# Retention output stage: normalised heads are transposed later, behind a following matmul group on the tensor engine

A Trainium2 kernel in Tile, reviewed for correctness before it was run.

## The reference

~~~python
import math
import jax, jax.numpy as jnp
from jax import lax
import numpy as np
D_MODEL = 1024
BATCH = 1
SEQ = 1024
DEPTH = 1
EXPAND = 2
D_MIX = EXPAND * D_MODEL
RET_WIDTH = D_MIX // 2
MLA_WIDTH = D_MIX - RET_WIDTH
RET_V_DIM = 128
RET_QK_DIM = 64
RET_HEADS = RET_WIDTH // RET_V_DIM
MLA_V = 128
MLA_NOPE = 64
MLA_ROPE = 32
MLA_HEADS = MLA_WIDTH // MLA_V
Q_LORA = 384
KV_LORA = 256
CHUNK = 128
Q_BLOCK = 128
ROPE_BASE = 10000.0
EPS = 1e-6
SPLIT_SIZES = (
    RET_HEADS * RET_QK_DIM,
    RET_HEADS * RET_QK_DIM,
    RET_WIDTH,
    RET_WIDTH,
    Q_LORA,
    KV_LORA,
    MLA_ROPE,
    MLA_WIDTH,
)
D_IN = sum(SPLIT_SIZES)
kernel_name = "hybrid_retention_mla_block"
def rms_norm(x, w):
    xf = x.astype(jnp.float32)
    y = xf * lax.rsqrt(jnp.mean(xf * xf, axis=-1, keepdims=True) + EPS)
    return (y * w.astype(jnp.float32)).astype(x.dtype)
def rope(x, positions):
    d = x.shape[-1]
    inv_freq = ROPE_BASE ** (-jnp.arange(0, d, 2, dtype=jnp.float32) / d)
    ang = positions.astype(jnp.float32)[:, :, None] * inv_freq
    if x.ndim == 4:
        ang = ang[:, :, None, :]
    cos, sin = jnp.cos(ang), jnp.sin(ang)
    xf = x.astype(jnp.float32)
    x1, x2 = xf[..., : d // 2], xf[..., d // 2:]
    return jnp.concatenate([x1 * cos - x2 * sin, x2 * cos + x1 * sin], axis=-1).astype(x.dtype)
def split_cols(t, sizes):
    out, off = [], 0
    for s in sizes:
        out.append(t[..., off:off + s])
        off += s
    return out
def retention_dir(q, k, v, log_gamma, include_diag):
    B, H, S, dk = q.shape
    dv = v.shape[-1]
    n = S // CHUNK
    qc = q.reshape(B, H, n, CHUNK, dk)
    kc = k.reshape(B, H, n, CHUNK, dk)
    vc = v.reshape(B, H, n, CHUNK, dv)
    idx = jnp.arange(CHUNK, dtype=jnp.float32)
    diff = idx[:, None] - idx[None, :]
    mask = diff >= 0 if include_diag else diff > 0
    lg = log_gamma[:, None, None]
    decay_intra = jnp.where(mask[None], jnp.exp(lg * jnp.maximum(diff, 0.0)[None]), 0.0)
    scores = jnp.einsum('bhnik,bhnjk->bhnij', qc, kc) * decay_intra[None, :, None]
    intra = jnp.einsum('bhnij,bhnjv->bhniv', scores, vc)
    k_decay = jnp.exp(log_gamma[:, None] * (CHUNK - 1 - idx)[None])
    kv_chunk = jnp.einsum('bhnjk,bhnjv->bhnkv', kc * k_decay[None, :, None, :, None], vc)
    chunk_decay = jnp.exp(log_gamma * CHUNK)[None, :, None, None]
    def step(state, kv):
        return state * chunk_decay + kv, state
    init = jnp.zeros((B, H, dk, dv), jnp.float32)
    _, states = lax.scan(step, init, jnp.moveaxis(kv_chunk, 2, 0))
    states = jnp.moveaxis(states, 0, 2)
    q_decay = jnp.exp(log_gamma[:, None] * (idx + 1.0)[None])
    cross = jnp.einsum('bhnik,bhnkv->bhniv', qc * q_decay[None, :, None, :, None], states)
    return (intra + cross).reshape(B, H, S, dv)
def setup_inputs(seed: int = 0) -> dict:
    key = jax.random.key(seed)
    ks = jax.random.split(key, 24)
    f32 = jnp.float32
    def nrm(k, shape, scale):
        return jax.random.normal(k, shape, f32) * scale
    def gain(k, shape):
        return 1.0 + 0.02 * jax.random.normal(k, shape, f32)
    x = jax.random.normal(ks[0], (BATCH, SEQ, D_MODEL), f32)
    c = jax.random.normal(ks[1], (BATCH, D_MODEL), f32)
    offsets = jax.random.randint(ks[2], (BATCH, 1), 0, 4096, dtype=jnp.int32)
    positions = jnp.arange(SEQ, dtype=jnp.int32)[None, :] + offsets
    heads = np.arange(RET_HEADS, dtype=np.float32)
    base_logit = jnp.asarray(np.log(2.0 ** (5.0 + heads) - 1.0), f32)
    return {
        "x": x,
        "c": c,
        "positions": positions,
        "norm_w": gain(ks[3], (D_MODEL,)),
        "w_ada": nrm(ks[4], (D_MODEL, 3 * D_MODEL), 0.2 * D_MODEL ** -0.5),
        "b_ada": nrm(ks[5], (3 * D_MODEL,), 0.02),
        "w_in": nrm(ks[6], (D_MODEL, D_IN), D_MODEL ** -0.5),
        "ret_decay_logit_fwd": base_logit + 0.1 * jax.random.normal(ks[7], (RET_HEADS,), f32),
        "ret_decay_logit_bwd": base_logit + 0.1 * jax.random.normal(ks[8], (RET_HEADS,), f32),
        "ret_gn_w": gain(ks[9], (RET_HEADS, RET_V_DIM)),
        "q_norm_w": gain(ks[10], (Q_LORA,)),
        "w_uq": nrm(ks[11], (Q_LORA, MLA_HEADS * (MLA_NOPE + MLA_ROPE)), Q_LORA ** -0.5),
        "kv_norm_w": gain(ks[12], (KV_LORA,)),
        "w_ukv": nrm(ks[13], (KV_LORA, MLA_HEADS * (MLA_NOPE + MLA_V)), KV_LORA ** -0.5),
        "qn_nope_w": gain(ks[14], (MLA_NOPE,)),
        "qn_rope_w": gain(ks[15], (MLA_ROPE,)),
        "kn_nope_w": gain(ks[16], (MLA_NOPE,)),
        "kn_rope_w": gain(ks[17], (MLA_ROPE,)),
        "mla_out_norm_w": gain(ks[18], (MLA_WIDTH,)),
        "w_out": nrm(ks[19], (D_MIX, D_MODEL), D_MIX ** -0.5),
    }
def reference(x, c, positions, norm_w, w_ada, b_ada, w_in, ret_decay_logit_fwd,
              ret_decay_logit_bwd, ret_gn_w, q_norm_w, w_uq, kv_norm_w, w_ukv,
              qn_nope_w, qn_rope_w, kn_nope_w, kn_rope_w, mla_out_norm_w, w_out):
    f32 = jnp.float32
    B, S, _ = x.shape
    for _layer in range(DEPTH):
        mod = jax.nn.silu(c) @ w_ada + b_ada
        shift, scale, gate = jnp.split(mod, 3, axis=-1)
        h = rms_norm(x, norm_w) * (1.0 + scale[:, None, :]) + shift[:, None, :]
        proj = h @ w_in
        r_q, r_k, r_v, r_g, m_cq, m_ckv, m_kr, m_g = split_cols(proj, SPLIT_SIZES)
        rq = rope(r_q.reshape(B, S, RET_HEADS, RET_QK_DIM), positions)
        rk = rope(r_k.reshape(B, S, RET_HEADS, RET_QK_DIM), positions) * (RET_QK_DIM ** -0.5)
        rv = r_v.reshape(B, S, RET_HEADS, RET_V_DIM)
        rq = rq.transpose(0, 2, 1, 3).astype(f32)
        rk = rk.transpose(0, 2, 1, 3).astype(f32)
        rv = rv.transpose(0, 2, 1, 3).astype(f32)
        lg_f = jax.nn.log_sigmoid(ret_decay_logit_fwd.astype(f32))
        lg_b = jax.nn.log_sigmoid(ret_decay_logit_bwd.astype(f32))
        o_fwd = retention_dir(rq, rk, rv, lg_f, True)
        o_bwd = jnp.flip(retention_dir(jnp.flip(rq, 2), jnp.flip(rk, 2), jnp.flip(rv, 2),
                                       lg_b, False), 2)
        o = o_fwd + o_bwd
        mu = jnp.mean(o, axis=-1, keepdims=True)
        var = jnp.mean(jnp.square(o - mu), axis=-1, keepdims=True)
        o = (o - mu) * lax.rsqrt(var + EPS) * ret_gn_w.astype(f32)[None, :, None, :]
        o = o.transpose(0, 2, 1, 3).reshape(B, S, RET_WIDTH).astype(x.dtype)
        ret_out = o * jax.nn.silu(r_g)
        cq = rms_norm(m_cq, q_norm_w)
        q = (cq @ w_uq).reshape(B, S, MLA_HEADS, MLA_NOPE + MLA_ROPE)
        q_nope, q_rope = q[..., :MLA_NOPE], q[..., MLA_NOPE:]
        ckv = rms_norm(m_ckv, kv_norm_w)
        kv = (ckv @ w_ukv).reshape(B, S, MLA_HEADS, MLA_NOPE + MLA_V)
        k_nope, v = kv[..., :MLA_NOPE], kv[..., MLA_NOPE:]
        q_nope = rms_norm(q_nope, qn_nope_w)
        q_rope = rope(rms_norm(q_rope, qn_rope_w), positions)
        k_nope = rms_norm(k_nope, kn_nope_w)
        k_rope = rope(rms_norm(m_kr, kn_rope_w), positions)
        sm_scale = (MLA_NOPE + MLA_ROPE) ** -0.5
        nb = S // Q_BLOCK
        qn_blk = jnp.moveaxis(q_nope.reshape(B, nb, Q_BLOCK, MLA_HEADS, MLA_NOPE), 1, 0)
        qr_blk = jnp.moveaxis(q_rope.reshape(B, nb, Q_BLOCK, MLA_HEADS, MLA_ROPE), 1, 0)
        def attend(blk):
            qn, qr = blk
            s = (jnp.einsum('bqhd,bkhd->bhqk', qn, k_nope)
                 + jnp.einsum('bqhd,bkd->bhqk', qr, k_rope))
            p = jax.nn.softmax(s.astype(f32) * sm_scale, axis=-1).astype(v.dtype)
            return jnp.einsum('bhqk,bkhd->bqhd', p, v)
        att = lax.map(attend, (qn_blk, qr_blk))
        att = jnp.moveaxis(att, 0, 1).reshape(B, S, MLA_WIDTH)
        mla_out = rms_norm(att, mla_out_norm_w) * jax.nn.silu(m_g)
        y = jnp.concatenate([ret_out, mla_out], axis=-1) @ w_out
        x = x + gate[:, None, :] * y
    return x
_drawn_inputs = setup_inputs
def setup_inputs(seed=0):
    import zlib
    import numpy as np
    out = dict(_drawn_inputs(seed))
    spreads = {}
    factors = {'norm_w': 8.0,
     'b_ada': 3.923,
     'ret_gn_w': 8.0,
     'q_norm_w': 8.0,
     'kv_norm_w': 8.0,
     'qn_nope_w': 8.0,
     'qn_rope_w': 8.0,
     'kn_nope_w': 8.0,
     'kn_rope_w': 8.0,
     'mla_out_norm_w': 8.0}
    for name, (base, spread) in spreads.items():
        noise = np.random.default_rng([zlib.crc32(name.encode()), seed]).standard_normal(out[name].shape)
        drawn = base * np.exp(spread * noise) if base else spread * noise
        out[name] = __import__('jax').numpy.asarray(drawn.astype(out[name].dtype))
    for name, factor in factors.items():
        out[name] = (out[name] * factor).astype(out[name].dtype)
    return out
~~~

## The kernel before

This version passed the check below.

Parts that the change does not touch are left out, as marked.

~~~python
from contextlib import ExitStack
import numpy as np
import concourse.bass as bass
import concourse.tile as tile
from concourse import mybir
from concourse.masks import make_identity
F32 = mybir.dt.float32
F32R = mybir.dt.float32r
I32 = mybir.dt.int32
AF = mybir.ActivationFunctionType
ALU = mybir.AluOpType
AX = mybir.AxisListType
PSUM = bass.MemoryType.PSUM
DRAM = bass.MemoryType.DRAM
P = 128
D = 1024
S = 1024
KT = D // P
NT = S // P
H = 8
QL = 384
KL = 256
EPS = 1e-6
MAGIC = 12582912.0
def body(tc, I, O):
    nc = tc.nc
    V, A, G, T, SY = nc.vector, nc.scalar, nc.gpsimd, nc.tensor, nc.sync
    top = ExitStack()
    const = top.enter_context(tc.tile_pool(name="const", bufs=1))
    dram = top.enter_context(tc.tile_pool(name="dram", bufs=1, space=DRAM))
    def ctile(name, cols, dt=F32):
        return const.tile([P, cols], dt, name=name, tag=name)
    sm_in = ctile("small", SMALL_N)
    SY.dma_start(out=sm_in, in_=I["small"])
    pos_i = ctile("pos", NT, I32)
    A.dma_start(out=pos_i, in_=I["pos"])
    (c_sb, nw, bada, lgt, gnw, qnw, kvnw, qk96, rw, monw, rowc, invf, rel) = (
        sm_in[:, o:o + n] for o, n in SMALL.values())
    rel = rel.rearrange("p (a b) -> p a b", a=3)
    ident = ctile("ident", P)
    make_identity(nc, ident)
    ones = ctile("ones", 1)
    V.memset(ones, 1.0)
    neghalf = ctile("neghalf", 24)
    V.memset(neghalf, -0.5)
    epst = ctile("epst", 24)
    V.memset(epst, EPS)
    def rstd(out, ms, n):
        e = const.tile([P, 24], F32, name="rs_e", tag="rs_e", bufs=3)
        G.tensor_tensor(out=e[:, :n], in0=ms, in1=epst[:, :n], op=ALU.add)
        G.tensor_tensor(out=out, in0=e[:, :n], in1=neghalf[:, :n], op=ALU.pow)
    def mm3(out, lh, ll, rh, rl, first, last, **kw):
        T.matmul(out, lh, rh, start=first, stop=False, **kw)
        T.matmul(out, lh, rl, start=False, stop=False, **kw)
        T.matmul(out, ll, rh, start=False, stop=last, **kw)
    p_lat = None
    s_h = ExitStack()
    s_ring = ExitStack()
    p_h = s_h.enter_context(tc.tile_pool(name="ph", bufs=1, side="left", reuse_waits="tile"))
    p_ring = s_ring.enter_context(tc.tile_pool(name="ring", bufs=7, side="right", reuse_waits="tile"))
    def split(raw, shape, tag_h="wh", tag_l="wl", pool=None, eng=G):
        pool = pool or p_ring
        n = raw.shape[1]
        hi = pool.tile([P, n], F32R, name=tag_h, tag=tag_h)
        lo = pool.tile([P, n], F32R, name=tag_l, tag=tag_l)
        A.copy(out=hi, in_=raw)
        eng.tensor_tensor(out=lo, in0=raw, in1=hi, op=ALU.subtract)
        return hi.rearrange(*shape[0], **shape[1]), lo.rearrange(*shape[0], **shape[1])
    def wpage(src, n, k, pool=None, tag="wr", bufs=2):
        raw = (pool or p_ring).tile([P, n], F32, name="wr", tag=tag, bufs=bufs)
        SY.dma_start(out=raw, in_=src)
        return split(raw, (("p (k n) -> p k n",), {"k": k}))
    ps1 = ExitStack()
    pp = ps1.enter_context(tc.tile_pool(name="ps1", bufs=1, space=PSUM, reuse_waits="tile"))
    def acc(n=512):
        return pp.tile([P, n], F32, name="acc", tag="acc", bufs=NACC)
    def sm(n=512):
        return pp.tile([P, n], F32, name="sm", tag="sm", bufs=8 - NACC)
    hh = [p_h.tile([P, S], F32R, name=f"hh{k}", tag=f"hh{k}") for k in range(KT)]
    hl = [p_h.tile([P, S], F32R, name=f"hl{k}", tag=f"hl{k}") for k in range(KT)]
# ... lines 81 to 84 left out
    p_rc = rts.enter_context(tc.tile_pool(name="rc", bufs=1, side="left", reuse_waits="tile"))
    st = ExitStack()
    p_st = st.enter_context(tc.tile_pool(name="start", bufs=1, side="left", reuse_waits="tile"))
    sc_col = ctile("sc_col", KT)
    A.activation(sc_col, c_sb, AF.Silu)
    sc = p_ring.tile([P, D], F32, name="sc", tag="wh")
    def bcast_row(dst, r):
        for half in range(2):
            ps = sm()
            for q in range(4):
                t = half * 4 + q
                T.matmul(ps[:, ts_(q)], r[:, t:t + 1].broadcast_to([P, P]), ident, start=True, stop=True)
            A.copy(out=dst[:, half * 512:(half + 1) * 512], in_=ps)
    bcast_row(sc, sc_col)
    xn = p_st.tile([P, KT, S], F32, name="xn", tag="xn")
    r_x = ctile("r_x", NT)
    msq = ctile("msq", NT)
    def wa_tile(f, pool, tag, bufs):
        wa = pool.tile([P, D], F32, name="wa", tag=tag, bufs=bufs)
        SY.dma_start(out=wa, in_=I["w_ada"][f])
        return wa
    ld = {}
    def load(*what):
        for kind, n in what:
            src = {"s": I["w_ada"][KT + n], "b": I["w_ada"][n], "x": I["x"][ts_(n)], "w": I["w_ret"][0][n % 4]}[kind]
            if kind == "w":
                t_ = p_ring.tile([P, D], F32, name="wr", tag="wr", bufs=2)
            elif kind == "x" and n in WLX:
                t_ = p_ring.tile([P, D], F32, name="xl", tag="wl")
            else:
                t_ = p_st.tile([P, D], F32, name="x", tag="xw", bufs=XW)
            SY.dma_start(out=t_, in_=src)
            ld[kind, n] = t_
    def x_tile(t, bank):
# ... lines 119 to 128 left out
        for z in range(2):
            ps = bank()
            for q in range(4):
                T.transpose(ps[:, ts_(q)], x_[:, ts_(4 * z + q)], ident)
            dst, src = xn[:, 4 * z:4 * z + 4, ts_(t)], ps.rearrange("p (a b) -> p a b", a=4)
            if z == 0:
# ... lines 135 to 140 left out
    def modulation(k):
        mp = p_st.tile([P, 2], F32, name="mp", tag="mp", bufs=3)
# ... lines 143 to 146 left out
        b1 = p_st.tile([P, 2], F32, name="b1", tag="b1", bufs=3)
# ... lines 148 to 151 left out
    def features(k, half):
        sl = slice(half * 512, half * 512 + 512)
        A.activation(xn[:, k, sl], xn[:, k, sl], AF.Identity, bias=b1s[k][:, 1:2], scale=b1s[k][:, 0:1])
        i0 = A.copy(out=hh[k][:, sl], in_=xn[:, k, sl])
        V.tensor_tensor(out=hl[k][:, sl], in0=xn[:, k, sl], in1=hh[k][:, sl], op=ALU.subtract)
        return i0
    w0, acc0 = [], []
    def w_page(j):
        w0.append(split(ld["w", j], (("p (k n) -> p k n",), {"k": 2}), eng=V))
    def products(k, lo, hi):
        wh, wl = w0[k // 2]
        for t in range(lo, hi):
            mm3(acc0[t], hh[k][:, ts_(t)], hl[k][:, ts_(t)], wh[:, k % 2], wl[:, k % 2], k == 0, k == KT - 1)
    rtmp = p_ring.tile([P, 4, NT, 32], F32, name="rtmp", tag="wh")
    load(*(("x", t) for t in range(4)), ("s", 0), ("b", 0), ("w", 0), *(("x", t) for t in range(4, 8)))
# ... lines 167 to 174 left out
    for t in range(4, 8):
        x_tile(t, sm)
    acc0 += [sm() for _ in range(4)]
    for k in range(KT):
        if k:
            modulation(k)
        if k % 2 == 0 and k + 2 < KT:
            load(("w", k // 2 + 1))
        if 3 <= k + 2 < KT:
            load(("s", k + 2), ("b", k + 2))
        if k and k % 2 == 0:
            w_page(k // 2)
        for half in range(2):
# ... lines 188 to 212 left out
    kfac = const.tile([P, H, 2], F32, name="kfac", tag="kfac")
# ... lines 214 to 216 left out
    qfac = p_rc.tile([P, H, P], F32, name="qfac", tag="qfac")
    mask = p_rc.tile([P, H, P], F32, name="mask", tag="mask")
    after = ExitStack()
    after.enter_context(tc.issue_after(x_last.ins))
    for h in range(H):
        A.activation(qfac[:, h], rel[:, 2], AF.Exp, scale=lgs[:, h:h + 1])
        mt = p_st.tile([P, P], F32, name="mt", tag="mt", bufs=2)
        m2 = p_st.tile([P, P], F32, name="m2", tag="m2", bufs=1)
# ... lines 225 to 229 left out
    Cr = const.tile([P, NT, 32], F32, name="Cr", tag="Cr")
    Sr = const.tile([P, NT, 32], F32, name="Sr", tag="Sr")
# ... lines 232 to 245 left out
    for bits in (9, 21, 33):
        cst = np.floor(rest * 2.0 ** bits) / 2.0 ** bits
        parts.append(float(cst))
        rest -= cst
    parts.append(float(np.float32(rest)))
    V.tensor_copy(out=yy, in_=ang)
    for cst in parts:
# ... lines 253 to 258 left out
    V.tensor_scalar(out=yy, in0=yy, scalar1=PI_IN, scalar2=-PI_IN, op0=ALU.min, op1=ALU.max)
    after = tc.issue_after(x_last.ins)
    after.__enter__()
    A.activation(Sr, yy, AF.Sin)
# ... lines 263 to 265 left out
    after.__exit__(None, None, None)
    st.close()
    p_ret = rts.enter_context(tc.tile_pool(name="ret", bufs=1, side="left", reuse_waits="tile"))
    retD = dram.tile([H, P, S], F32, name="retD")
    mgD = dram.tile([H, P, S], F32, name="mgD")
    rbuf = [p_ret.tile([P, 8, 64], F32, name=f"rb{i}", tag=f"rb{i}") for i in range(2)]
    kz = [p_ret.tile([P, 2, P], F32, name=f"kz{i}", tag=f"kz{i}") for i in range(2)]
    for b_ in kz:
        G.memset(b_, 0.0)
    for g in range(4):
        w = w0 if g == 0 else [wpage(I["w_ret"][g][j], 1024, 2) for j in range(4)]
        vv = []
        ST = p_ret.tile([P, NT, 2, P], F32, name="ST", tag="ST")
        sT = [None] * NT
        qdT = [None] * NT
        for t in range(NT):
            if g == 0 and t < NB0:
                ps = acc0[t]
            else:
                ps = acc()
                for k in range(KT):
                    wh, wl = w[k // 2]
                    mm3(ps, hh[k][:, ts_(t)], hl[k][:, ts_(t)], wh[:, k % 2], wl[:, k % 2], k == 0, k == KT - 1)
            v_ = p_ret.tile([P, 2, P], F32, name="v", tag="v", bufs=9)
            A.copy(out=v_.rearrange("p h d -> p (h d)"), in_=ps[:, 256:512])
            vv.append(v_)
            xq = ps[:, 0:256]
            if g == 0 and NACC <= t < NB0:
                xq = p_ret.tile([P, 256], F32, name="xq", tag="o", bufs=5)
                A.copy(out=xq, in_=ps[:, 0:256])
            xq = xq.rearrange("p (a d) -> p a d", d=32)
            t1 = p_ret.tile([P, 4, 2, 32], F32, name="t1", tag="t1", bufs=2)
            t2 = p_ret.tile([P, 4, 2, 32], F32, name="t2", tag="t2", bufs=2)
# ... lines 299 to 307 left out
            kd = p_ret.tile([P, 2, 2, 64], F32, name="kd", tag="kd", bufs=2)
            V.tensor_tensor(out=kd, in0=r_[:, 4:7:2].unsqueeze(2).broadcast_to([P, 2, 2, 64]),
                            in1=kfac[:, 2 * g:2 * g + 2].unsqueeze(3).broadcast_to([P, 2, 2, 64]), op=ALU.mult)
            tp = sm(384)
            for a, c0 in enumerate((0, 2, 5)):
                T.transpose(tp[:, ts_(a)], r_[:, c0:c0 + 2].rearrange("p a b -> p (a b)"), ident)
            qT_ = p_ret.tile([P, 2, P], F32, name="qT", tag="qT", bufs=2)
            A.copy(out=qT_.rearrange("p a b -> p (a b)"), in_=tp[:, 0:256])
            kz_ = kz[t % 2]
            for h in range(2):
                A.copy(out=kz_[64 * h:64 * h + 64, h], in_=tp[64 * h:64 * h + 64, 256:384])
            qdT_ = p_ret.tile([P, 2, P], F32, name="qdT", tag="qdT", bufs=8)
            V.tensor_tensor(out=qdT_, in0=tp[:, 0:256].rearrange("p (a b) -> p a b", a=2),
                            in1=qfac[:, 2 * g:2 * g + 2], op=ALU.mult)
            scp = sm(256)
            for h in range(2):
                T.matmul(scp[:, ts_(h)], kz_[:, h], qT_[:, h], start=True, stop=True)
            sT_ = p_ret.tile([P, 2, P], F32, name="sT", tag="sT", bufs=8)
            V.tensor_tensor(out=sT_, in0=scp.rearrange("p (h d) -> p h d", h=2), in1=mask[:, 2 * g:2 * g + 2],
                            op=ALU.mult)
            sT[t], qdT[t] = sT_, qdT_
            kv = sm(256)
            for h in range(2):
                T.matmul(kv[:, ts_(h)], kd[:, h].rearrange("p a b -> p (a b)"), v_[:, h], start=True, stop=True)
# ... lines 332 to 340 left out
            if t > 0:
                A.copy(out=ST[64:128, t - 1], in_=kvv[64:128])
        for t in range(NT - 2, 0, -1):
            for h in range(2):
                V.scalar_tensor_tensor(out=ST[64:128, t - 1, h], in0=ST[64:128, t, h],
                                       scalar=gch[64:128, 2 * g + h:2 * g + h + 1], in1=ST[64:128, t - 1, h],
                                       op0=ALU.mult, op1=ALU.add)
        wg = [wpage(I["w_rg"][g][j], 1024, 4) for j in range(2)]
        sg = p_ret.tile([P, 2, S], F32, name="sg", tag="sg")
        for h in range(2):
            for half in range(2):
                ps = acc()
                for k in range(KT):
                    wh, wl = wg[k // 4]
                    rh = hh[k][:, half * 512:half * 512 + 512]
                    rl = hl[k][:, half * 512:half * 512 + 512]
                    mm3(ps, wh[:, k % 4, ts_(h)], wl[:, k % 4, ts_(h)], rh, rl, k == 0, k == KT - 1)
                A.activation(sg[:, h, half * 512:half * 512 + 512], ps, AF.Silu)
        for half in range(2):
            mv = p_ret.tile([P, 4, 2, 2], F32, name="mv", tag="mv", bufs=2)
            ob = []
            for q in range(4):
                t = half * 4 + q
                op = sm(256)
                lo, hi = (64, 128) if t == 0 else (0, 64) if t == NT - 1 else (0, 128)
                for h in range(2):
                    T.matmul(op[:, ts_(h)], sT[t][:, h], vv[t][:, h], start=True, stop=False)
                    T.matmul(op[:, ts_(h)], qdT[t][lo:hi, h], ST[lo:hi, t, h], start=False, stop=True)
                o_ = p_ret.tile([P, 2, P], F32, name="o", tag="o", bufs=5)
                A.copy(out=o_.rearrange("p h d -> p (h d)"), in_=op)
                for h in range(2):
                    bs = p_ret.tile([P, 6], F32, name="bs", tag="bs", bufs=4)
                    V.bn_stats(out=bs, in_=o_[:, h])
                    V.bn_aggr(out=mv[:, q, h], in_=bs)
                ob.append(o_)
            rst = p_ret.tile([P, 4, 2], F32, name="rst", tag="rst", bufs=2)
            rstd(rst.rearrange("p a b -> p (a b)"), mv[:, :, :, 1].rearrange("p a b -> p (a b)"), 8)
            for q in range(4):
                for h in range(2):
                    V.tensor_scalar(out=ob[q][:, h], in0=ob[q][:, h], scalar1=mv[:, q, h, 0:1],
                                    scalar2=rst[:, q, h:h + 1], op0=ALU.subtract, op1=ALU.mult)
            for h in range(2):
                tp = sm()
                for q in range(4):
                    T.transpose(tp[:, ts_(q)], ob[q][:, h], ident)
                ro = p_ret.tile([P, 512], F32, name="ro", tag="ro", bufs=2)
                V.scalar_tensor_tensor(out=ro, in0=tp, scalar=gnw[:, 2 * g + h:2 * g + h + 1],
                                       in1=sg[:, h, half * 512:half * 512 + 512], op0=ALU.mult, op1=ALU.mult)
                SY.dma_start(out=retD[2 * g + h, :, half * 512:half * 512 + 512], in_=ro)
    def mla_gate(n, pool, tag):
        wg = [wpage(I["w_mg"][n][j], 1024, 4) for j in range(2)]
        for h in range(2):
            for half in range(2):
                ps = acc()
                sl = slice(half * 512, half * 512 + 512)
                for k in range(KT):
                    wh, wl = wg[k // 4]
                    mm3(ps, wh[:, k % 4, ts_(h)], wl[:, k % 4, ts_(h)], hh[k][:, sl], hl[k][:, sl],
                        k == 0, k == KT - 1)
                mo = pool.tile([P, 512], F32, name=tag, tag=tag, bufs=2)
                A.activation(mo, ps, AF.Silu)
                A.dma_start(out=mgD[2 * n + h, :, sl], in_=mo)
    for n in range(MG0):
        mla_gate(n, p_ret, "ro")
    rts.close()
    s_ck, s_cq = ExitStack(), ExitStack()
    p_ck = s_ck.enter_context(tc.tile_pool(name="latk", bufs=1, side="right", reuse_waits="tile"))
    p_lat = s_cq.enter_context(tc.tile_pool(name="latq", bufs=1, side="right", reuse_waits="tile"))
    lw = ExitStack()
    p_lw = lw.enter_context(tc.tile_pool(name="latw", bufs=1, side="right", reuse_waits="tile"))
    cqh = [p_lat.tile([P, S], F32R, name=f"cqh{j}", tag=f"cqh{j}") for j in range(3)]
    cql = [p_lat.tile([P, S], F32R, name=f"cql{j}", tag=f"cql{j}") for j in range(3)]
    ckh = [p_ck.tile([P, S], F32R, name=f"ckh{j}", tag=f"ckh{j}") for j in range(2)]
    ckl = [p_ck.tile([P, S], F32R, name=f"ckl{j}", tag=f"ckl{j}") for j in range(2)]
    mtab = {}
    for i, (nm, tab) in enumerate((("Cq", Cr), ("Sq", Sr), ("Ck", Cr), ("Sk", Sr))):
        m = p_lat.tile([P, NT, 2, 16], F32, name=nm, tag=nm)
# ... lines 418 to 421 left out
    krp = p_lat.tile([P, NT, 2, 16], F32, name="krp", tag="krp")
    def mla_rope(out, x, Ct, St, n, pool):
        t1 = pool.tile([P, n, 2, 16], F32, name=f"rp1_{n}", tag=f"rp1_{n}", bufs=2)
        t2 = pool.tile([P, n, 2, 16], F32, name=f"rp2_{n}", tag=f"rp2_{n}", bufs=2)
# ... lines 426 to 429 left out
    def gate_column():
        sc2 = p_lw.tile([P, D], F32, name="sc2", tag="sc2")
# ... lines 432 to 437 left out
    for unit in range(2):
# ... lines 439 to 442 left out
        for half in range(2):
            nrm = []
            if unit == 0 and half == 1:
                gate_column()
            for q in range(4):
                t = half * 4 + q
                ps = acc(n)
                for k in range(KT):
                    wh, wl = w[k // 2]
                    mm3(ps, hh[k][:, ts_(t)], hl[k][:, ts_(t)], wh[:, k % 2], wl[:, k % 2], k == 0, k == KT - 1)
                np_ = len(parts_)
                ss = p_lw.tile([P, 2], F32, name="ss", tag="ss", bufs=2)
                for i, (c0, c1) in enumerate(parts_):
                    jk = p_lw.tile([P, 384], F32, name="jk", tag="jk", bufs=1)
# ... lines 457 to 459 left out
                rr = p_lw.tile([P, 2], F32, name="rr", tag="rr", bufs=2)
                G.tensor_tensor(out=rr[:, :np_], in0=ss[:, :np_], in1=neghalf[:, :np_], op=ALU.pow)
                a_ = p_lw.tile([P, 384], F32, name="cn", tag="cn", bufs=6)
# ... lines 463 to 465 left out
                if unit == 1:
                    mla_rope(krp[:, t:t + 1], a_[:, 256:288].rearrange("p (n a d) -> p n a d", n=1, a=2),
                             mtab["Ck"][:, t], mtab["Sk"][:, t], 1, p_lw)
                nrm.append(a_)
            for j in range(len(his)):
                tp = sm()
                for q in range(4):
                    T.transpose(tp[:, ts_(q)], nrm[q][:, ts_(j)], ident)
                sl = slice(half * 512, half * 512 + 512)
                A.activation(his[j][:, sl], tp, AF.Copy, scale=wts[:, j:j + 1])
                V.scalar_tensor_tensor(out=los[j][:, sl], in0=tp, scalar=wts[:, j:j + 1], in1=his[j][:, sl],
                                       op0=ALU.mult, op1=ALU.subtract)
    for n in range(MG0, 4):
        mla_gate(n, p_lat, "mo")
    lw.close()
    xyD = dram.tile([KT, P, S], F32, name="xyD")
    so = ExitStack()
    p_o = so.enter_context(tc.tile_pool(name="reto", bufs=1, side="right", reuse_waits="tile"))
    ohl = [[p_o.tile([P, S], F32R, name=f"o{n}{k}", tag=f"o{n}{k}") for n in "hl"] for k in range(2)]
    raws = [p_o.tile([P, S], F32, name="wro", tag="wro", bufs=2) for _ in range(2)]
    s_h.close()
    p_o2 = so.enter_context(tc.tile_pool(name="reto2", bufs=1, side="left", reuse_waits="tile"))
    ohl += [[p_o2.tile([P, S], F32R, name=f"o{n}{k}", tag=f"o{n}{k}") for n in "hl"] for k in range(2, KT)]
    oh, ol = zip(*ohl)
    for k in range(KT):
        raw = raws[k] if k < 2 else p_o.tile([P, S], F32, name="wro", tag="wro", bufs=2)
        SY.dma_start(out=raw, in_=retD[k])
        A.copy(out=oh[k], in_=raw)
        eng = V if k % 2 == 0 else G
        eng.tensor_tensor(out=ol[k], in0=raw, in1=oh[k], op=ALU.subtract)
    for f in range(KT):
        wh, wl = wpage(I["w_out"][f][0], 1024, KT)
        for z in range(2):
            sl = slice(z * 512, z * 512 + 512)
            ps = acc() if z == 0 else sm()
            for k in range(KT):
                mm3(ps, wh[:, k], wl[:, k], oh[k][:, sl], ol[k][:, sl], k == 0, k == KT - 1)
            xt = p_o2.tile([P, 512], F32, name="xt", tag="xt", bufs=4)
            SY.dma_start(out=xt, in_=I["xT"][f][:, sl])
            V.scalar_tensor_tensor(out=xt, in0=ps, scalar=modg[:, f:f + 1], in1=xt, op0=ALU.mult, op1=ALU.add)
            A.dma_start(out=xyD[f][:, sl], in_=xt)
# ... lines 507 to 513 left out
    p_v = s_v.enter_context(tc.tile_pool(name="pv", bufs=1, side="left", reuse_waits="tile"))
    p_qk = s_qk.enter_context(tc.tile_pool(name="pqk", bufs=1, side="left", reuse_waits="tile"))
    p_uw = s_uw.enter_context(tc.tile_pool(name="uw", bufs=1, side="left", reuse_waits="tile"))
    vall = p_v.tile([P, H, S], F32, name="vall", tag="vall")
    sqa = p_v.tile([P, S], F32, name="sqa", tag="sqa")
    q4 = [p_qk.tile([P, 4, H, 96], F32, name=f"q4{i}", tag=f"q4{i}") for i in range(2)]
    k4 = [p_qk.tile([P, 4, H, 96], F32, name=f"k4{i}", tag=f"k4{i}") for i in range(2)]
    qs = [q4[t // 4][:, t % 4] for t in range(NT)]
    ks = [k4[t // 4][:, t % 4] for t in range(NT)]
    for t in range(NT):
        ss = p_uw.tile([P, 24], F32, name="ss2", tag="ss2", bufs=2)
        for z in range(2):
            ps = acc(384)
            for j in range(3):
                wh, wl = wuq[j]
                c_ = slice(384 * z, 384 * z + 384)
                mm3(ps, cqh[j][:, ts_(t)], cql[j][:, ts_(t)], wh[:, 0, c_], wl[:, 0, c_], j == 0, j == 2)
            hs = slice(4 * z, 4 * z + 4)
            pv_ = ps.rearrange("p (h d) -> p h d", h=4)
            A.copy(out=qs[t][:, hs], in_=pv_)
            sq = p_ring.tile([P, 4, 96], F32, name="sq2", tag="wr", bufs=2)
# ... lines 535 to 538 left out
        for j in range(2):
            wh, wl = wkv[j][0]
            mm3(ps, ckh[j][:, ts_(t)], ckl[j][:, ts_(t)], wh[:, 0, 0:512], wl[:, 0, 0:512], j == 0, j == 1)
        pk = ps.rearrange("p (h d) -> p h d", h=8)
        A.copy(out=ks[t][:, :, 0:64], in_=pk)
        sq = p_ring.tile([P, H, 64], F32, name="sq3", tag="wr", bufs=2)
# ... lines 545 to 548 left out
        rr = p_uw.tile([P, 24], F32, name="rr2", tag="rr2", bufs=2)
# ... lines 550 to 560 left out
    p_hd = s_hd.enter_context(tc.tile_pool(name="hd", bufs=2, side="left", reuse_waits="tile"))
    sc_ = 96.0 ** -0.5
    def hd_pair(nm):
        return (p_hd.tile([P, S], F32R, name=nm + "h", tag=nm + "h"), p_hd.tile([P, S], F32R, name=nm + "l", tag=nm + "l"))
    def prep(h, bank):
        ops = {}
        def tr(nm, src, col, half):
            def go():
                if half == 0:
                    ops[nm] = hd_pair(nm)
                hi, lo = ops[nm]
                tp = bank()
                for q in range(4):
                    T.transpose(tp[0:96, ts_(q)], src[half * 4 + q][:, h], ident)
                sl = slice(half * 512, half * 512 + 512)
                A.activation(hi[0:96, sl], tp[0:96], AF.Copy, scale=qk96[0:96, col:col + 1])
                V.scalar_tensor_tensor(out=lo[0:96, sl], in0=tp[0:96], scalar=qk96[0:96, col:col + 1],
                                       in1=hi[0:96, sl], op0=ALU.mult, op1=ALU.subtract)
            return go
        def vsplit():
            vh = p_at.tile([P, S], F32R, name="vh", tag="vh", bufs=2)
            vl = p_at.tile([P, S], F32R, name="vl", tag="vl", bufs=2)
            A.copy(out=vh, in_=vall[:, h])
            G.tensor_tensor(out=vl, in0=vall[:, h], in1=vh, op=ALU.subtract)
            ops["v"] = (vh, vl)
        return ops, [tr("k", ks, 1, 0), tr("k", ks, 1, 1), tr("q", qs, 0, 0), tr("q", qs, 0, 1), vsplit]
    early = []
    def early_scores(i):
        (qh, ql), (kh, kl) = cur["q"], cur["k"]
        pr, st_ = early_pr[i], const.tile([P, 8], F32, name="ste", tag="ste", bufs=2)
        halves = []
        for half in range(2):
            sl = slice(half * 512, half * 512 + 512)
            ps = sm()
            mm3(ps, qh[0:96, ts_(i)], ql[0:96, ts_(i)], kh[0:96, sl], kl[0:96, sl], True, True)
            V.tensor_reduce(out=st_[:, half:half + 1], in_=ps, op=ALU.max, axis=AX.X)
# ... lines 597 to 602 left out
        G.tensor_scalar(out=pr, in0=pr, scalar1=st_[:, 6:7], scalar2=0.0, op0=ALU.mult, op1=ALU.add)
        early.append(pr)
    early_pr = [p_hd.tile([P, S], F32, name="epr", tag="q" + nm) for nm in "hl"]
    cur, todo = prep(0, sm)
    for p_ in todo[:4]:
        p_()
    for z, c0, n, h0 in ((0, 512, 256, 0), (1, 0, 512, 2), (1, 512, 256, 6)):
        if h0 in EARLY:
            early_scores(EARLY.index(h0))
        for t in range(NT):
            ps = acc(n)
            for j in range(2):
                wh, wl = wkv[j][z]
                mm3(ps, ckh[j][:, ts_(t)], ckl[j][:, ts_(t)], wh[:, 0, c0:c0 + n], wl[:, 0, c0:c0 + n], j == 0, j == 1)
            A.copy(out=vall[:, h0:h0 + n // P, ts_(t)], in_=ps.rearrange("p (h d) -> p h d", d=P))
    s_ck.close()
# ... lines 619 to 621 left out
    p_at = at.enter_context(tc.tile_pool(name="att", bufs=1, side="right", reuse_waits="tile"))
    pps = at.enter_context(tc.tile_pool(name="ps2", bufs=2, space=PSUM, reuse_waits="tile"))
    todo[4]()
    def pt_bank():
        return pps.tile([P, 512], F32, name="pt", tag="pt", bufs=PT)
    def scores(ops, i):
        (qh, ql), (kh, kl) = ops["q"], ops["k"]
        sp = pps.tile([P, S], F32, name="sp", tag="sp")
        for half in range(2):
            sl = slice(half * 512, half * 512 + 512)
            mm3(sp[:, sl], qh[0:96, ts_(i)], ql[0:96, ts_(i)], kh[0:96, sl], kl[0:96, sl], True, True)
        st_ = p_at.tile([P, 4], F32, name="st", tag="st", bufs=4)
        V.tensor_reduce(out=st_[:, 0:1], in_=sp, op=ALU.max, axis=AX.X)
        V.tensor_scalar(out=st_[:, 1:2], in0=st_[:, 0:1], scalar1=-sc_, scalar2=None, op0=ALU.mult)
        pr = p_at.tile([P, S], F32, name="pr", tag="pr", bufs=2 + SKEW)
        A.activation(pr, sp, AF.Exp, bias=st_[:, 1:2], scale=sc_, accum_out=st_[:, 2:3])
        V.reciprocal(out=st_[:, 3:4], in_=st_[:, 2:3])
        G.tensor_scalar(out=pr, in0=pr, scalar1=st_[:, 3:4], scalar2=0.0, op0=ALU.mult, op1=ALU.add)
        return pr
    pbuf = {}
    def turn(pr, i):
        if i % 2 == 0:
            pbuf["h"] = [p_at.tile([P, 4, 256], F32R, name="ph", tag="ph", bufs=4) for _ in range(2)]
            pbuf["l"] = [p_at.tile([P, 4, 256], F32R, name="pl", tag="pl", bufs=4) for _ in range(2)]
        ph, pl = pbuf["h"], pbuf["l"]
        c_ = slice((i % 2) * P, (i % 2) * P + P)
        for half in range(2):
            tp = pt_bank()
            for q in range(4):
                T.transpose(tp[:, ts_(q)], pr[:, ts_(half * 4 + q)], ident)
            tv = tp.rearrange("p (a b) -> p a b", a=4)
            A.copy(out=ph[half][:, :, c_], in_=tv)
            V.tensor_tensor(out=pl[half][:, :, c_], in0=tv, in1=ph[half][:, :, c_], op=ALU.subtract)
    def values(ops, h, i):
        vh, vl = ops["v"]
        ph, pl = pbuf["h"], pbuf["l"]
        po = pps.tile([P, 256], F32, name="po", tag="po", bufs=PO)
        for j in range(NT):
            mm3(po, vh[:, ts_(j)], vl[:, ts_(j)], ph[j // 4][:, j % 4], pl[j // 4][:, j % 4], j == 0, j == NT - 1)
        sl = slice(256 * (i // 2), 256 * (i // 2) + 256)
        if h < H - 1:
            A.copy(out=vall[:, h, sl], in_=po)
            return
        sq = p_at.tile([P, 256], F32, name="sqh", tag="sqh", bufs=2)
        A.activation(sq, po, AF.Square)
        V.scalar_tensor_tensor(out=vall[:, h, sl], in0=po, scalar=monw[:, h:h + 1], in1=last["mg"][:, sl],
                               op0=ALU.mult, op1=ALU.mult)
        hi, lo = last["uh"]
        A.copy(out=hi[:, sl], in_=vall[:, h, sl])
        V.tensor_tensor(out=lo[:, sl], in0=vall[:, h, sl], in1=hi[:, sl], op=ALU.subtract)
        V.tensor_tensor(out=sqa[:, sl], in0=sqa[:, sl], in1=sq, op=ALU.add)
    def head_end(h):
        if h == 0:
            A.activation(sqa, vall[:, h], AF.Square)
        elif h < H - 1:
            sq = p_at.tile([P, S], F32, name="sqh", tag="sqh", bufs=2)
            G.tensor_tensor(out=sq, in0=vall[:, h], in1=vall[:, h], op=ALU.mult)
            G.tensor_tensor(out=sqa, in0=sqa, in1=sq, op=ALU.add)
        if h < H - 1:
            mg = p_at.tile([P, S], F32, name="mg", tag="mg", bufs=2)
            SY.dma_start(out=mg, in_=mgD[h])
            V.tensor_scalar(out=mg, in0=mg, scalar1=monw[:, h:h + 1], scalar2=None, op0=ALU.mult)
            G.tensor_tensor(out=vall[:, h], in0=vall[:, h], in1=mg, op=ALU.mult)
    uh, w3, last = {}, {}, {}
    def usplit(h, hi, lo, eng):
        def go():
            A.copy(out=hi, in_=vall[:, h])
            eng.tensor_tensor(out=lo, in0=vall[:, h], in1=hi, op=ALU.subtract)
            uh[h] = (hi, lo)
        return go
    def w3page(f):
        def go():
            raw = p_at.tile([P, D], F32, name="mg", tag="mg", bufs=2)
            SY.dma_start(out=raw, in_=I["w_out"][f][1])
            hi, lo = w3h[:, f % 3], w3l[:, f % 3]
            A.copy(out=hi, in_=raw)
            G.tensor_tensor(out=lo, in0=raw, in1=hi, op=ALU.subtract)
            w3[f] = (hi, lo)
        return go
    def last_begin():
        last["mg"] = p_at.tile([P, S], F32, name="mg", tag="mg", bufs=2)
        SY.dma_start(out=last["mg"], in_=mgD[H - 1])
    heads, queue = {0: cur}, []
    for n in range(H * NT + SKEW):
        h, i = divmod(n, NT)
        if n < H * NT:
            if i == 0 and h + 1 < H:
                heads[h + 1], todo = prep(h + 1, pt_bank)
            elif i == 0:
                u3h = p_qk.tile([P, 3, S], F32R, name="u3h", tag="q40")
                u3l = p_qk.tile([P, 3, S], F32R, name="u3l", tag="q41")
                w3h = p_qk.tile([P, 3, D], F32R, name="w3h", tag="k40")
                w3l = p_qk.tile([P, 3, D], F32R, name="w3l", tag="k41")
                todo = [w3page(0), usplit(0, *hd_pair("k"), G), usplit(1, *hd_pair("q"), V), w3page(1),
                        usplit(2, u3h[:, 0], u3l[:, 0], V), usplit(3, u3h[:, 1], u3l[:, 1], G)]
                last_begin()
                uh[H - 1] = last["uh"] = (u3h[:, 2], u3l[:, 2])
            pr = early[n] if n < len(EARLY) else scores(heads[h], i)
        if n >= SKEW:
            lh, li, lp = queue.pop(0)
            turn(lp, li)
            if li % 2:
# ... lines 724 to 726 left out
        if n < H * NT:
            for at_, go in zip(PREP_0 if h == 0 else PREP_AT if h + 1 < H else range(1, NT), todo):
                if at_ == i:
                    go()
            queue.append((h, i, pr))
    usplit(4, p_at.tile([P, S], F32R, name="vh", tag="vh", bufs=2), p_at.tile([P, S], F32R, name="vl", tag="vl", bufs=2), G)()
    usplit(5, *hd_pair("k"), G)()
    usplit(6, *hd_pair("q"), V)()
    rb3 = sqa
    def branch_norm():
        ssq = pps.tile([P, 256], F32, name="po", tag="po", bufs=PO)
# ... lines 738 to 743 left out
        for z in range(2):
            ps = pt_bank()
            for q in range(4):
                t = 4 * z + q
                T.matmul(ps[:, ts_(q)], r3[:, t:t + 1].broadcast_to([P, P]), ident, start=True, stop=True)
            A.copy(out=rb3[:, z * 512:z * 512 + 512], in_=ps)
    for f in range(KT):
# ... lines 751 to 753 left out
        if f == KT - 1:
            out = [pt_bank()[:, 0:256] for _ in range(3)] + [pps.tile([P, 256], F32, name="po", tag="po", bufs=PO)]
        elif f % 3 == 2:
            out = [pt_bank(), pt_bank()]
        else:
            ys = pps.tile([P, S], F32, name="sp", tag="sp")
# ... lines 760 to 762 left out
        for y, sl in zip(out, cols):
            for k in range(H):
                uh_, ul_ = uh[k]
                mm3(y, hi[:, ts_(k)], lo[:, ts_(k)], uh_[:, sl], ul_[:, sl], k == 0, k == H - 1)
        if f == 0:
            branch_norm()
        for y, sl in zip(out, cols):
            xt = p_at.tile([P, n], F32, name="pl", tag="pl", bufs=4)
            SY.dma_start(out=xt, in_=xyD[f][:, sl])
            yt = p_at.tile([P, n], F32, name="pr", tag="pr", bufs=2 + SKEW)
            V.tensor_tensor(out=yt, in0=y, in1=rb3[:, sl], op=ALU.mult)
            V.scalar_tensor_tensor(out=xt, in0=yt, scalar=modg[:, f:f + 1], in1=xt, op0=ALU.mult, op1=ALU.add)
            SY.dma_start(out=O["out"][ts_(f), sl], in_=xt)
    at.close()
    s_hd.close()
# ... lines 778 to 780 left out
SMALL, SMALL_N = {}, 0
for _n, _w in (("c", KT), ("norm_w", KT), ("b_ada", 24), ("logits", 16), ("gn_w", H), ("q_norm_w", 3), ("kv_norm_w", 2),
               ("qk96", 2), ("rope_w", 64), ("mla_out_norm_w", H), ("rowc", 8), ("invf", 32), ("rel", 3 * P)):
    SMALL[_n] = (SMALL_N, _w)
    SMALL_N += _w
PT, PO, SKEW = 3, 1, 2
PREP_AT = (0, 1, 3, 5, 6)
PREP_0 = (2, 4, 5, 6, 6)
NB0, NACC, XW = 8, 4, 8
WLX = (6, 7)
XDVE, KACT = (3, 6), 1
MG0 = 2
EARLY = (2, 6)
TWO_PI = 2 * np.pi
PI_IN = 3.1415925
HALF_PI = float(np.float32(np.pi / 2))
def layout(x, c, positions, norm_w, w_ada, b_ada, w_in, ret_decay_logit_fwd, ret_decay_logit_bwd, ret_gn_w,
           q_norm_w, w_uq, kv_norm_w, w_ukv, qn_nope_w, qn_rope_w, kn_nope_w, kn_rope_w, mla_out_norm_w, w_out):
    col = lambda a: np.ascontiguousarray(a.reshape(-1, P).T)
    i = np.arange(P, dtype=np.float32)
    a = {}
    a["x"] = x[0]
# ... lines 803 to 827 left out
    a["rel"] = rel.reshape(P, 3 * P)
    a["small"] = np.concatenate([a.pop(n) for n in SMALL], 1)
    q, k, v, g = (w_in[:, s:e] for s, e in ((0, 512), (512, 1024), (1024, 2048), (2048, 3072)))
    cq, ckv, mg = w_in[:, 3072:3456], w_in[:, 3456:3744], w_in[:, 3744:]
# ... lines 832 to 843 left out
    a["w_out"] = w_out.reshape(2, KT, P, KT, P).transpose(3, 0, 2, 1, 4).reshape(KT, 2, P, D)
    return {n: np.ascontiguousarray(m) for n, m in a.items()}
def kernel(**inputs):
    import concourse.bacc as bacc
    from concourse.bass_utils import run_bass_kernel_spmd
    arrays = layout(**{n: np.asarray(a) for n, a in inputs.items()})
    nc = bacc.Bacc("TRN2", target_bir_lowering=False, num_devices=1)
    ins = {n: nc.dram_tensor(n, a.shape, mybir.dt.from_np(a.dtype), kind="ExternalInput").ap()
           for n, a in arrays.items()}
    outs = {"out": nc.dram_tensor("out", (D, S), F32, kind="ExternalOutput").ap()}
    with tile.TileContext(nc, schedule_with_timeline_sim=True) as tc:
        body(tc, ins, outs)
    r = run_bass_kernel_spmd(nc, [arrays], core_ids=[0])
    return np.ascontiguousarray(r.results[0]["out"].T)[None]
~~~

## The change

The transposes that finish each half of the retention outputs wait for group-norm statistics from the vector and GPSIMD engines, and the tensor engine can stall there. The change splits this stage into `outputs(half)`, which computes and normalises, and a deferred closure `finish`, which transposes, gates and stores. Each closure is queued in `pending` and traced after a later block of independent matmuls: the second gate, the second projection tile of the next head pair, or the MLA gate. `tc.issue_after` keeps the transposes behind the last matmul of that block, so dense matmul work covers the normalisation latency.

~~~diff
--- before.py
+++ after.py
@@ -51,9 +51,9 @@
         G.tensor_tensor(out=out, in0=e[:, :n], in1=neghalf[:, :n], op=ALU.pow)
     def mm3(out, lh, ll, rh, rl, first, last, **kw):
         T.matmul(out, lh, rh, start=first, stop=False, **kw)
         T.matmul(out, lh, rl, start=False, stop=False, **kw)
-        T.matmul(out, ll, rh, start=False, stop=last, **kw)
+        return T.matmul(out, ll, rh, start=False, stop=last, **kw)
     p_lat = None
     s_h = ExitStack()
     s_ring = ExitStack()
     p_h = s_h.enter_context(tc.tile_pool(name="ph", bufs=1, side="left", reuse_waits="tile"))
@@ -271,8 +271,12 @@
     rbuf = [p_ret.tile([P, 8, 64], F32, name=f"rb{i}", tag=f"rb{i}") for i in range(2)]
     kz = [p_ret.tile([P, 2, P], F32, name=f"kz{i}", tag=f"kz{i}") for i in range(2)]
     for b_ in kz:
         G.memset(b_, 0.0)
+    pending = []
+    def turn_outputs(last):
+        with tc.issue_after(last.ins):
+            pending.pop(0)()
     for g in range(4):
         w = w0 if g == 0 else [wpage(I["w_ret"][g][j], 1024, 2) for j in range(4)]
         vv = []
         ST = p_ret.tile([P, NT, 2, P], F32, name="ST", tag="ST")
@@ -284,9 +288,11 @@
             else:
                 ps = acc()
                 for k in range(KT):
                     wh, wl = w[k // 2]
-                    mm3(ps, hh[k][:, ts_(t)], hl[k][:, ts_(t)], wh[:, k % 2], wl[:, k % 2], k == 0, k == KT - 1)
+                    last = mm3(ps, hh[k][:, ts_(t)], hl[k][:, ts_(t)], wh[:, k % 2], wl[:, k % 2], k == 0, k == KT - 1)
+                if pending and t == PEND:
+                    turn_outputs(last)
             v_ = p_ret.tile([P, 2, P], F32, name="v", tag="v", bufs=9)
             A.copy(out=v_.rearrange("p h d -> p (h d)"), in_=ps[:, 256:512])
             vv.append(v_)
             xq = ps[:, 0:256]
@@ -346,18 +352,19 @@
                                        scalar=gch[64:128, 2 * g + h:2 * g + h + 1], in1=ST[64:128, t - 1, h],
                                        op0=ALU.mult, op1=ALU.add)
         wg = [wpage(I["w_rg"][g][j], 1024, 4) for j in range(2)]
         sg = p_ret.tile([P, 2, S], F32, name="sg", tag="sg")
-        for h in range(2):
+        def gate(h):
             for half in range(2):
                 ps = acc()
                 for k in range(KT):
                     wh, wl = wg[k // 4]
                     rh = hh[k][:, half * 512:half * 512 + 512]
                     rl = hl[k][:, half * 512:half * 512 + 512]
-                    mm3(ps, wh[:, k % 4, ts_(h)], wl[:, k % 4, ts_(h)], rh, rl, k == 0, k == KT - 1)
+                    last = mm3(ps, wh[:, k % 4, ts_(h)], wl[:, k % 4, ts_(h)], rh, rl, k == 0, k == KT - 1)
                 A.activation(sg[:, h, half * 512:half * 512 + 512], ps, AF.Silu)
-        for half in range(2):
+            return last
+        def outputs(half):
             mv = p_ret.tile([P, 4, 2, 2], F32, name="mv", tag="mv", bufs=2)
             ob = []
             for q in range(4):
                 t = half * 4 + q
@@ -378,26 +385,35 @@
             for q in range(4):
                 for h in range(2):
                     V.tensor_scalar(out=ob[q][:, h], in0=ob[q][:, h], scalar1=mv[:, q, h, 0:1],
                                     scalar2=rst[:, q, h:h + 1], op0=ALU.subtract, op1=ALU.mult)
-            for h in range(2):
-                tp = sm()
-                for q in range(4):
-                    T.transpose(tp[:, ts_(q)], ob[q][:, h], ident)
-                ro = p_ret.tile([P, 512], F32, name="ro", tag="ro", bufs=2)
-                V.scalar_tensor_tensor(out=ro, in0=tp, scalar=gnw[:, 2 * g + h:2 * g + h + 1],
-                                       in1=sg[:, h, half * 512:half * 512 + 512], op0=ALU.mult, op1=ALU.mult)
-                SY.dma_start(out=retD[2 * g + h, :, half * 512:half * 512 + 512], in_=ro)
+            def finish(g=g, sg=sg):
+                for h in range(2):
+                    tp = sm()
+                    for q in range(4):
+                        T.transpose(tp[:, ts_(q)], ob[q][:, h], ident)
+                    ro = p_ret.tile([P, 512], F32, name="ro", tag="ro", bufs=2)
+                    V.scalar_tensor_tensor(out=ro, in0=tp, scalar=gnw[:, 2 * g + h:2 * g + h + 1],
+                                           in1=sg[:, h, half * 512:half * 512 + 512], op0=ALU.mult, op1=ALU.mult)
+                    SY.dma_start(out=retD[2 * g + h, :, half * 512:half * 512 + 512], in_=ro)
+            pending.append(finish)
+        gate(0)
+        outputs(0)
+        last = gate(1)
+        turn_outputs(last)
+        outputs(1)
     def mla_gate(n, pool, tag):
         wg = [wpage(I["w_mg"][n][j], 1024, 4) for j in range(2)]
         for h in range(2):
             for half in range(2):
                 ps = acc()
                 sl = slice(half * 512, half * 512 + 512)
                 for k in range(KT):
                     wh, wl = wg[k // 4]
-                    mm3(ps, wh[:, k % 4, ts_(h)], wl[:, k % 4, ts_(h)], hh[k][:, sl], hl[k][:, sl],
-                        k == 0, k == KT - 1)
+                    last = mm3(ps, wh[:, k % 4, ts_(h)], wl[:, k % 4, ts_(h)], hh[k][:, sl], hl[k][:, sl],
+                               k == 0, k == KT - 1)
+                if pending and h:
+                    turn_outputs(last)
                 mo = pool.tile([P, 512], F32, name=tag, tag=tag, bufs=2)
                 A.activation(mo, ps, AF.Silu)
                 A.dma_start(out=mgD[2 * n + h, :, sl], in_=mo)
     for n in range(MG0):
@@ -789,8 +805,9 @@
 NB0, NACC, XW = 8, 4, 8
 WLX = (6, 7)
 XDVE, KACT = (3, 6), 1
 MG0 = 2
+PEND = 1
 EARLY = (2, 6)
 TWO_PI = 2 * np.pi
 PI_IN = 3.1415925
 HALF_PI = float(np.float32(np.pi / 2))
~~~

## The check

The check is the build for the chip, then a run in the instruction-level simulator with its race detector on. The run must end, and the outputs must be finite and agree with the reference within bounds. The ways it can end:

A. it passes
B. a data race: two accesses to the same memory (SBUF, PSUM or DRAM) that nothing orders, a PSUM bank conflict among them
C. a semaphore race: a wait that different increments can meet, or an increment or clear that is not ordered with a wait and can change what the wait sees
D. deadlock or hang: instructions wait on each other for ever, whether the build finds the cycle, the simulator stops, or the run times out
E. NaN or inf turns up in an output or on the way
F. wrong values: finite, but they differ from the reference by more than the check allows
G. a read of memory that was never written or still holds another tile's data, or an access out of bounds
H. the build refuses the kernel: no space, an operand or instruction that the hardware rules do not allow, or a check of the builder such as low-precision accumulation
I. the chip stops the program with an error

## The review, before the run

**Count of deferred closures.** Each `g` runs `gate(0)`, `outputs(0)` (one pending), `last = gate(1)`, `turn_outputs(last)` (zero), `outputs(1)` (one). For `g` = 1 to 3, `if pending and t == PEND` pops it at `t` = 1. At `g` = 0, `NB0` = 8 sends every `t` through `acc0`, but nothing is pending. The `g` = 3 leftover is popped in `mla_gate(0, p_ret, "ro")` at `h` = 1, `half` = 0, before `rts.close()`. Eight closures are queued and eight run, so every `retD` half is written. Later `mla_gate` calls find the list empty.

**Closure binding.** `finish(g=g, sg=sg)` freezes the two names that the outer loop rebinds. `ob` and `half` belong to one call of `outputs`. `gate` and `outputs` run inside the iteration that defines them, so `wg`, `ST`, `sT`, `qdT` and `vv` are current. `last` is local in `gate` and `mla_gate`. The body-level `last` becomes a dict only later, at `uh, w3, last = {}, {}, {}`.

**Tag `o`, 5 slots.** Four `ob` tiles stay live across the deferral. After `outputs(0)`, the next four are written only after the first `finish` is traced. After `outputs(1)`, the next `o` tile in the visible code is in `outputs(0)` of the following `g`, after the pop at `t` = 1. The `xq` tiles of the same tag exist only at `g == 0`, with nothing pending. No slot waits on a reader traced later.

**Tag `sg`, 1 slot.** This is the least forgiving buffer. The deferred reader of group `g` runs at `t` = 1 of `g+1`. The new `sg` is first written in `gate(0)` after all eight `t`, so the old tile is released first. Within a group, the first `finish` reads both `sg[:, 0]` and `sg[:, 1]`, and it is traced after `gate(1)` has written the second.

**Tag `ro`, 2 slots, shared with `mo`.** The order in `mla_gate(0)` is two `mo`, two `ro`, then `mo`. Each has its DMA traced directly after its producer. The `turn_outputs` call precedes the `mo` allocation, so no `mo` is held open across it.

**PSUM.** `finish` uses `sm` banks (4) while the covering group sits in an `acc` bank (4). Each `tp` is consumed at once. The open `acc` tile at `t` = 1 does not need `finish` for its release. Transposes in another bank cannot clear that group's written-bits.

**Deadlock.** The new edges run from the transposes to a matmul traced earlier. That matmul needs weights, `hh`/`hl` and an `acc` bank. Earlier `acc` banks drain through the `sg` activations, through the `v` copy and rope, or in `mla_gate` through the `mo` activations, none of which needs the deferred work. Ring pages `wh`/`wl` (7 slots) hold at most `w` (4) plus `wg` (2) until matmuls traced earlier release them. All dependencies and slot releases point backwards in code order.

**Other reuse.** `mv`, `rst` and `bs` are finished inside `outputs`. `ST`, `sT`, `qdT` and `v` are read by the `op` matmuls, still before the next group rewrites them. `retD` remains a tracked DRAM tile, read much later.

**API.** `mm3` now returns the last `T.matmul`, whose `.ins` feeds `issue_after`. The existing code uses `x_last.ins` the same way. The transposes are on that same engine, so an edge without a semaphore is enough. The data dependencies on `ob`, `tp` and `sg` remain Tile's.

**Capacity and numerics.** No tag, shape or buffer count changes. The arithmetic and accumulation order per group are the same. The partition limits `lo, hi` that avoid unwritten ends of `ST` are unchanged.

**Least trusted place:** the lifetimes of `sg` and `o` across the group boundary. With `PEND` = 1 both close in time. Some rope and state lines are not shown and could use tag `o`, though nothing suggests it.

A 0.91, B 0.01, C 0.01, D 0.03, E 0.005, F 0.01, G 0.01, H 0.01, I 0.005

Forecast: A

## The result

The version passed the check. It also gave the right result on a Trainium2 chip.

## An earlier try

An earlier version of this change produced NaN or inf:

~~~text
NonfiniteError: retD_748 has 65536 nan elements, 50%
~~~

From that version to this one:

~~~diff
--- before.py
+++ after.py
@@ -380,19 +380,19 @@
                     V.bn_stats(out=bs, in_=o_[:, h])
                     V.bn_aggr(out=mv[:, q, h], in_=bs)
                 ob.append(o_)
             rst = p_ret.tile([P, 4, 2], F32, name="rst", tag="rst", bufs=2)
             rstd(rst.rearrange("p a b -> p (a b)"), mv[:, :, :, 1].rearrange("p a b -> p (a b)"), 8)
             for q in range(4):
                 for h in range(2):
                     V.tensor_scalar(out=ob[q][:, h], in0=ob[q][:, h], scalar1=mv[:, q, h, 0:1],
                                     scalar2=rst[:, q, h:h + 1], op0=ALU.subtract, op1=ALU.mult)
-            def finish():
+            def finish(g=g, sg=sg):
                 for h in range(2):
                     tp = sm()
                     for q in range(4):
                         T.transpose(tp[:, ts_(q)], ob[q][:, h], ident)
                     ro = p_ret.tile([P, 512], F32, name="ro", tag="ro", bufs=2)
                     V.scalar_tensor_tensor(out=ro, in0=tp, scalar=gnw[:, 2 * g + h:2 * g + h + 1],
                                            in1=sg[:, h, half * 512:half * 512 + 512], op0=ALU.mult, op1=ALU.mult)
                     SY.dma_start(out=retD[2 * g + h, :, half * 512:half * 512 + 512], in_=ro)
             pending.append(finish)
~~~

## Which parts matter

Each of these was run through the same check:

- the change without its part at lines 382 to 389 (from `for h in range(2):`) of the kernel before: produced NaN or inf ("NonfiniteError: retD_748 has 131072 nan elements, 100%")

## Why

**The head index, decided by the earlier try.** The closure for half 1 is queued at the end of one trip of `for g in range(4)` and runs at `t == PEND` of the next. A Python closure looks up a free name when it runs. With plain `def finish():` the late call therefore saw the next `g`.

Counted out, group 0's half 1 goes to `retD[2]` and `retD[3]`, group 1's to heads 4 and 5, and group 2's to heads 6 and 7. The last closure runs in `mla_gate`, where `g` is still 3, and overwrites heads 6 and 7. Nobody writes the second half of `retD[0]` and `retD[1]`.

The readback `SY.dma_start(out=raw, in_=retD[k])` takes 128 × 1024 = 131072 elements. Half of that is 65536, exactly "retD_748 has 65536 nan elements, 50%". The message does not name the head; heads 0 and 1 follow from the indices.

By the same count, heads 2 to 5 would have held another group's second half, scaled with the wrong `gnw` column. By the code that damage would be finite; the run stopped before it could be compared.

`def finish(g=g, sg=sg):` evaluates both names when the closure is made. That is the whole difference between the two versions.

**Which binding was needed.** At `t` = 1 the name `sg` still holds the old tile, because `sg = p_ret.tile(...)` stands after the `t` loop. After the last group it is not rebound before `mla_gate`. By the code, `g=g` does the repair and `sg=sg` is a safeguard; neither was run alone.

**The run with a part left out.** The old transpose loop then stays inside `outputs`, and the calls `gate(0)` to `outputs(1)`, which belong to the same part, are gone. `gate` and `outputs` are then defined and never called, `pending` stays empty, and the guarded pops do nothing. `retD` is never written, which fits 131072 NaN, 100%. This run says nothing about ordering.

**Slot lifetimes.** `sg` has one slot. Its late readers are traced at `t` = 1, before the next group's first write in `gate(0)`. `o` has five slots, and four `ob` tiles are held across the boundary; the next group's `o_` tiles come in `outputs(0)`, after that pop.

A `PEND` outside 0 to 7 would skip the pop. `gate(0)` would then write a new `sg` before the old tile's last reader in code order, and eight `ob` tiles would meet five slots. Not run.

**First half.** `finish` reads `sg[:, h]` for both heads. `last = gate(1)` stands before `turn_outputs(last)`, so `sg[:, 1]` is written first. Popping before `gate(1)` would read an unwritten half of the tile. Not run.

**Count and place.** Two closures per group give eight. Four are popped after `gate(1)`, three at `t == PEND`, and one by `if pending and h:` in `mla_gate`. That last one comes before `rts.close()`, while `p_ret` is open.

**PSUM and waits.** The transposes use `sm` banks, and the matmuls they follow use an `acc` bank. The edge from `tc.issue_after(last.ins)` points to a matmul traced earlier, and no earlier work needs the deferred result.

**Not settled.** No run isolates the issue edge, the `PEND` value or the `mla_gate` pop, and no timing is shown.

## On a chip

For correctness little is left open here, because the result states that this version also gave the right values on a Trainium2 chip. Whether the delayed transposes really hide the normalisation latency on the chip rests on nothing shown.

## The review in hindsight

The forecast was right. The step that decided it is "`finish(g=g, sg=sg)` freezes the two names that the outer loop rebinds", together with the count of eight closures queued and eight run before `rts.close()`. The earlier try confirms that this binding is where the change had broken.

One real weakness is emphasis. The review closed the binding in a sentence and named the lifetimes of `sg` and `o` as least trusted. It did not say what a missing binding would do, although `retD[2 * g + h, ...]` shows it: group 0's second half would land in heads 2 and 3 and leave half of heads 0 and 1 unwritten. It also did not separate the two names; at `PEND = 1` only `g` has changed by the time of the late call.

## What to carry to other kernels

When a block of kernel code becomes a closure that runs in a later loop trip, list every free name in it and ask what each holds at the moment of the call. Bind those that the loop rebinds, above all the ones that index an output. Then count closures queued against closures run, and check that each output slice is written once. Work the NaN count back to a tile shape: half of one row block here pointed to misdirected writes, and all of it to calls that never happened.
